# A change to a kernel

A Trainium2 kernel in raw Bass. Each change is traced through the code before it is run; then its result is given, and at the end why.

## The inputs

From the reference program:

~~~python
D_MODEL = 1024
BATCH = 1
SEQ = 256
DEPTH = 2
N_MIXERS = 2
N_META = 16
D_FF = 2816
CONV_WIDTH = 3
HEAD_DIM = 64
V_DIM = 2 * HEAD_DIM
N_HEADS = D_MODEL // (2 * HEAD_DIM)
ROT_DIM = HEAD_DIM // 4
ROPE_THETA = 500000.0
Q_BLOCK = 128
FRONT_PAD = Q_BLOCK - N_META
N_CONV_LAYERS = (DEPTH + N_MIXERS - 1) // N_MIXERS
N_ATTN_LAYERS = DEPTH // N_MIXERS
NORM_EPS = 1e-6
SUBLN_EPS = 1e-5
NEG_INF = -1e30
DEPTH_2 = 1
HEAD_DIM_2 = 128
DSA_HEADS = 4
MOBA_HEADS = 4
IDX_HEADS = 8
IDX_DIM = 64
DSA_TOPK_MAX = 256
MOBA_BLOCK = 256
MOBA_TOPK = 3
D_FF_2 = -(-8 * D_MODEL // 768) * 256
ROPE_THETA_2 = 10000.0
EPS = 1e-6
NEG = -1e30
DSA_Q_BLOCK = 128
MOBA_Q_BLOCK = 32
DSA_W = DSA_HEADS * HEAD_DIM_2
MOBA_W = MOBA_HEADS * HEAD_DIM_2
IN_SIZES = (DSA_W, DSA_W, DSA_W, IDX_HEADS * IDX_DIM, IDX_DIM, IDX_HEADS,
            MOBA_W, MOBA_W, MOBA_W, D_MODEL, D_MODEL)
IN_W = sum(IN_SIZES)
N_MOD = 6
_drawn_inputs = setup_inputs
def setup_inputs(seed=0):
    out = dict(first_inputs(seed))
    for name, value in second_inputs(seed + 1).items():
        if name != "x":
            out[name + "_2"] = value
    return out
def setup_inputs(seed=0):
    import zlib
    import numpy as np
    out = dict(_drawn_inputs(seed))
    spreads = {}
    factors = {'attn_subln_g': 4.648,
     'ln_ffn2': 3.121,
     'b_mod_2': 3.16,
     'g_mix_norm_2': 8.0,
     'g_ffn_norm_2': 6.875,
     'g_q_dsa_2': 8.0,
     'g_k_dsa_2': 8.0,
     'g_q_moba_2': 8.0,
     'g_k_moba_2': 8.0}
    for name, (base, spread) in spreads.items():
        noise = np.random.default_rng([zlib.crc32(name.encode()), seed]).standard_normal(out[name].shape)
        drawn = base * np.exp(spread * noise) if base else spread * noise
        out[name] = __import__('jax').numpy.asarray(drawn.astype(out[name].dtype))
    for name, factor in factors.items():
        out[name] = (out[name] * factor).astype(out[name].dtype)
    return out
~~~

## The kernel

This version passes the check below. Parts that the changes do not touch are left out, as marked.

~~~python
import math
from contextlib import ExitStack
import numpy as np
import concourse.bass as bass
from concourse import mybir
F32, F32R, BF16 = mybir.dt.float32, mybir.dt.float32r, mybir.dt.bfloat16
ACT = mybir.ActivationFunctionType
ALU = mybir.AluOpType
AX = mybir.AxisListType
P = 128
D = 1024
KT = D // P
SEQ, META = 256, 16
TOK = SEQ + META
# ... lines 15 to 18 left out
GROUP = 4
# ... lines 20 to 48 left out
class Stage:
    def __init__(self, plan, name, units, tiles, tokens, k_outer, quad_banks=False, tail=False):
        self.name, self.units, self.tiles, self.T = name, units, tiles, tokens
        self.cols = SEQ + 2 if name == "gate_up" and plan["u"] > N_SHIFTED else tokens
        self.u0, self.t0 = plan["u"], plan["t"]
# ... lines 54 to 66 left out
        for n in range(units):
# ... lines 68 to 80 left out
            if last:
                done += 8 if k_outer else GROUP
# ... lines 83 to 86 left out
    def evicted(self, t):
        return t - self.e_shift
    def tile(self, g):
        if self.name != "w_in":
            return self.t0 + GROUP * g
        return self.t0 + GROUP * (g + 1 if g == 0 else g + 1 - ROW_GROUPS)
    def bank(self, t):
        first = 2 * GROUP if self.name == "w_in" else GROUP
        return (t - self.t0) % 4 if self.quad and t >= self.t0 + first else (t + self.shift) % 8
def build(nc, w_units, mod_units, x_in, vectors, constants, tables2, out):
    ctx = ExitStack()
    with ctx:
# ... lines 99 to 107 left out
        for layer in range(2):
# ... lines 109 to 115 left out
            else:
                stage("qkv", "qkv", 12, 24, TOK, False, True)
# ... lines 118 to 121 left out
        plan["shift"] = GROUP
# ... lines 123 to 131 left out
        for key, n_silu, n_event, n_tiles, x in (
                (("up", 0), 11, 11, FT, 8), ("conv_in", 0, 4, 8, 8), (("up", 1), 11, 11, FT, 8),
                (("up", 2), 11, 11, FT, 8), ("qkv", 0, 4, 8, 8), (("up", 3), 11, 11, FT, 8),
# ... lines 135 to 155 left out
        qk1 = at("qk1", free1 + 4 * TOK * 4, [P, 2, 4, TOK])
# ... lines 157 to 160 left out
        KB = 1024
# ... lines 162 to 168 left out
        gates = at("gates", 32 * KB, [P, 16, SEQ])
# ... lines 170 to 226 left out
        ps = ctx.enter_context(nc.psum_tensor("ps", [P, 8, 512], F32))
# ... lines 228 to 233 left out
        S = {n: sem(n) for n in (
            "hi_ready", "lo_ready", "hi_piece", "lo_piece", "eps_ready", "warm_ready", "warmed", "weights_used", "tile_done", "tile_evicted",
# ... lines 236 to 254 left out
        QK_GROUP, V_GROUP = (0, 2, 3, 5), (1, 4)
        ROW_BANKS = ((0, 1), (2, 3))
        ROW_V, ROW_QK = (0, 3), (1, 2, 4, 5)
        ROW_GAIN, ROW_ROOTS = (2, 3, 0, 1), (0, 1, 3, 4)
        def end_of(st):
            return st.u0 + st.units
# ... lines 261 to 268 left out
        def _(sp):
# ... lines 270 to 274 left out
            first_row = stages["w_in"].u0 + FIRST_ROW
# ... lines 276 to 289 left out
        def _(gp):
# ... lines 291 to 294 left out
            for u in range(MOD_UNITS):
# ... lines 296 to 299 left out
                if u == 3 * MOD_PER:
                    gp.wait_ge(S["x_ready"], X0["qkv"] + 1)
# ... lines 302 to 311 left out
        def _(pe):
            c = Count()
            def three_pass(dst, slot, col, hi, lo, start, stop):
                wh, wl = w_hi[:, slot, col:col + P], w_lo[:, slot, col:col + P]
                pe.matmul(dst, wh, hi, start=start, stop=False)
                pe.matmul(dst, wh, lo, start=False, stop=False)
                return pe.matmul(dst, wl, hi, start=False, stop=stop)
            def hi_passes(dst, slot, col, hi):
                pe.matmul(dst, w_hi[:, slot, col:col + P], hi, start=True, stop=False)
                pe.matmul(dst, w_lo[:, slot, col:col + P], hi, start=False, stop=False)
            def wait_bank(st, t, shift=0):
                n = st.evicted(t - (3 if st.quad else 7))
                if t < st.t0 + 8:
                    if st.after_tail:
                        return
                    if st.first_fresh:
                        n = st.evicted(st.t0)
                elif st.name == "w_in" and t < st.t0 + 3 * GROUP:
                    m = t - st.t0 - 2 * GROUP
                    rows_free(ROW_GROUPS - 2 + m // 2, m % 2)
                    return
                pe.wait_ge(S["tile_evicted"], n + shift)
# ... lines 334 to 342 left out
            def group(st, g, xs, i=0, x_base=None, bank_busy=None, between=None, halves=(0, 1)):
                for half in halves:
                    u = st.u0 + 2 * g + half + (1 if st.name == "w_in" else 0)
                    in_pieces = st.u0 == 0 and g == 0 and half == 0
                    if not in_pieces:
                        pe.wait_ge(S["lo_ready"], u + 1 + 4 * i)
                    for kk in range(4):
                        k = 4 * half + kk
                        hi_first = x_base is not None and k == 0 and st.u0 > 0
                        if hi_first:
                            pe.wait_ge(S["x_hi_ready"], x_base + 1)
                            for m in range(GROUP):
# ... lines 355 to 363 left out
                        if hi_first:
                            for m in range(GROUP):
# ... lines 366 to 368 left out
                        for m in range(0 if not hi_first else GROUP, GROUP):
# ... lines 370 to 374 left out
                            ins = three_pass(ps[:, st.bank(t), 0:st.cols], u % RING, (kk * GROUP + m) * P,
# ... lines 376 to 383 left out
            def paired(st, g, xs, bank_busy=None, between=None, halves=(0, 1)):
                for half in halves:
                    u = st.u0 + 2 * g + half + (1 if st.name == "w_in" else 0)
                    pe.wait_ge(S["lo_ready"], u + 1)
                    for n in range(8):
                        kk, pair = n % 4, n // 4
                        k = 4 * half + kk
                        for m in (2 * pair, 2 * pair + 1):
# ... lines 392 to 396 left out
                            ins = three_pass(ps[:, st.bank(t), 0:st.cols], u % RING, (kk * GROUP + m) * P,
# ... lines 398 to 405 left out
            def slab(st, xs, a_base, n, kk, tiles):
                u, k = st.u0 + n, 2 * n + kk
# ... lines 408 to 412 left out
            def k_outer(st, xs, a_base, done=(), done_units=0, busy=None):
                for n in range(st.units):
                    u = st.u0 + n
# ... lines 416 to 486 left out
            def group_0(st, x_base, part=None):
# ... lines 488 to 493 left out
                if st.u0 == 0:
# ... lines 495 to 502 left out
                group_0(st, x_base, part)
                spread(st.T, bank)
                c.up("rstd_kept")
                group(st, 1, (x_hi, x_lo), bank_busy=lambda m: wait_side(part, m))
            def gate_up(n, x_base, part=None):
                st = stages["up", n]
                first_groups(st, x_base, part)
                with pe.Fori(0, 4) as i:
                    group(st, 2, (x_hi, x_lo), i)
                    group(st, 3, (x_hi, x_lo), i)
                group(st, 10, (x_hi, x_lo))
            pe.wait_ge(S["warm_ready"], 1)
            for n in range(WARM):
                ins = pe.matmul(ps[:, 0, 0:TOK], ident_b[:, :], mask[:, :], start=True, stop=True)
            ins.then_inc(S["warmed"], 1)
            gate_up(0, 0)
            k_outer(stages["down", 0], (a_hi, a_lo), A0["up", 0])
            conv = stages["conv_in"]
            stats(stages["down", 0], conv)
            first_groups(conv, X0["conv_in"], 0)
            with pe.Fori(0, 2) as i:
                group(conv, 2, (x_hi, x_lo), i)
                group(conv, 3, (x_hi, x_lo), i)
            k_outer(stages["conv_out"], (a_hi, a_lo), A0["conv_in"])
            stats(stages["conv_out"], stages["up", 1])
            gate_up(1, X0["up", 1])
            k_outer(stages["down", 1], (a_hi, a_lo), A0["up", 1])
            stats(stages["down", 1], stages["up", 2])
            gate_up(2, X0["up", 2], 1)
            k_outer(stages["down", 2], (a_hi, a_lo), A0["up", 2])
            qkv = stages["qkv"]
            stats(stages["down", 2], qkv)
            def bank7_free():
                for name, n in (("v_stored", c.now("turned")), ("rotation_read", c.now("rotated")),
                                ("head_std", c.now("head_sums")), ("act_in_ready", I0["qkv"] + c.now("head_spread"))):
                    if n:
                        pe.wait_ge(S[name], n)
            def turn(g, w):
                at_token = (0, META, META + P)[w]
                bank7_free()
                pe.wait_ge(S["tile_evicted"], qkv.evicted(qkv.t0 + GROUP * (V_GROUP[g] + 1)))
                for m in range(4):
                    ins = pe.transpose(ps[:, 7, m * P:(m + 1) * P], v1_T[:, m, at_token:at_token + P], ident)
                ins.then_inc(S["turned"], 1)
                c.up("turned")
            def rot(g, m, bank=7):
                if g == 0 and m == 0:
                    pe.wait_ge(rope1_loaded, 32)
                if bank == 7:
# ... lines 552 to 558 stand in the diff
                g, j, qt = s // 4, s // 2 % 2, s % 2
                n = META + P * (qt + 1)
                pe.wait_ge(S["qk_ready"], 4 * g + 2 + 2 * j)
                if s:
                    pe.wait_ge(S["probs_ready"], 2 * s)
                at_q = META + P * qt
                for comp in range(2):
                    rows = slice(64 * comp, 64 * comp + 64)
                    pe.matmul(ps[:, 4 + comp, 0:n], qk1[rows, g % 2, j, at_q:at_q + P],
                              qk1[rows, g % 2, 2 + j, 0:n], start=True, stop=False)
                for comp in range(2):
                    ins = pe.matmul(ps[:, 4 + comp, n - P:n], ident_b[:, :], mask[:, TOK - P:TOK], start=False, stop=True)
                ins.then_inc(S["scored"], 1)
                c.up("scored")
            def turn_p(s):
                pe.wait_ge(S["weights_ready"], c.up("weights_ready"))
                if s:
                    pe.wait_ge(S["head_sq"], s)
                for w, at_key in enumerate((0, META, META + P)[:s % 2 + 2]):
                    ins = pe.transpose(ps[:, 6, w * P:(w + 1) * P], pair_b[:, 0, at_key:at_key + P], ident)
                ins.then_inc(S["p_turned"], 1)
                c.up("p_turned")
            def values(s):
                pe.wait_ge(S["pT_ready"], s + 1)
                n = s % 2 + 2
                pe.wait_ge(S["v_stored"], 3 * (s // 8) + n)
                for w in range(n):
                    ins = pe.matmul(ps[:, 6, 3 * P:4 * P], v1[:, w, s // 2, :], pT1[:, w, :],
                                    start=w == 0, stop=w == n - 1)
                ins.then_inc(S["pv_done"], 1)
                c.up("pv_done")
            def head_sums(squares, bank, columns=range(8), last=7):
                for n in columns:
                    ins = pe.matmul(ps[:, bank, n:n + 1], squares[:, n // 2, (n % 2) * P:(n % 2) * P + P], ones[:, 0:1],
                                    start=True, stop=True)
                if columns[-1] == last:
                    ins.then_inc(S["head_sums"], 1)
                    c.up("head_sums")
            def head_spread(heads, banks):
                pe.wait_ge(S["head_columns"], c.now("head_sums"))
                for h, bank in zip(heads, (b for b in banks for _ in range(2))):
                    for half in range(2):
                        n = 2 * h + half
                        ins = pe.matmul(ps[:, bank, (n % 4) * P:(n % 4) * P + P],
                                        head_col[:, 8 + n:9 + n].broadcast_to([P, P]), ident, start=True, stop=True)
                ins.then_inc(S["head_spread"], 1)
                c.up("head_spread")
            def subln_sums(half, columns=range(8), last=7):
                bank7_free()
# ... lines 608 to 615 left out
            group_0(qkv, X0["qkv"], 2)
            spread(TOK, side_bank(qkv))
            c.up("rstd_kept")
            paired(qkv, 1, xs, bank_busy=lambda m: wait_side(2, m), between={
                1: [lambda: rot(0, 0)], 2: [lambda: rot(0, 2)], 3: [lambda: rot(0, 1)], 4: [lambda: rot(0, 3)],
                7: [lambda: scores(0)]})
            paired(qkv, 2, xs, between={
# ... lines 623 to 628 left out
            paired(qkv, 3, xs, between={
# ... lines 630 to 633 left out
            paired(qkv, 4, xs, between={
# ... lines 635 to 640 left out
            paired(qkv, 5, xs, between={
# ... lines 642 to 653 left out
            def early_slab(k):
                pe.wait_ge(S["tile_evicted"], attn_out.evicted(attn_out.t0))
                slab(attn_out, a_in, A0["qkv"], k // 2, k % 2, early)
            def late_tile(i):
# ... lines 658 to 664 left out
                else:
                    pe.wait_ge(S["act_in_ready"], I0["qkv"] + 4)
                for k in range(6):
                    u = attn_out.u0 + k // 2
# ... lines 669 to 672 left out
            def last_unit():
                u = attn_out.u0 + 3
                pe.wait_ge(S["lo_ready"], u + 1)
                for m in range(8):
                    for k in (6, 7):
                        if m == 0:
                            pe.wait_ge(S["a_ready"], A0["qkv"] + k + 1)
# ... lines 680 to 722 left out
            def small_group():
                u = w_in.u0
# ... lines 725 to 742 left out
            def key_and_weights():
                pe.wait_ge(S["tile_evicted"], w_in.evicted(w_in.t0 + GROUP))
# ... lines 745 to 754 left out
            def rotate_qi(r):
                pe.wait_ge(S["tile_evicted"], w_in.evicted(w_in.t0 + GROUP * 2))
# ... lines 757 to 769 left out
            def turn_tab(n):
                bank7_free()
                pe.wait_ge(S["tab_scaled"], n + 1)
                for comp in range(2):
                    for qt in range(2):
                        at_col = (2 * comp + qt) * P
                        ins = pe.transpose(ps[:, 7, at_col:at_col + P], gates[:, 2 * n + comp, qt * P:(qt + 1) * P], ident)
# ... lines 777 to 785 left out
            def rows(j, between):
                for half in range(2):
                    u = w_in.u0 + FIRST_ROW + 2 * j + half
# ... lines 789 to 792 left out
                    for n, (kk, qt) in enumerate(order):
                        k = 4 * half + kk
                        wh, wl = (w[:, u % RING, 4 * P * kk:4 * P * (kk + 1)] for w in (w_hi, w_lo))
                        if k == 0 and j == 0:
                            pe.wait_ge(S["tile_evicted"], w_in.evicted(w_in.t0 + GROUP))
# ... lines 798 to 803 left out
                        dst = ps[:, ROW_BANKS[j % 2][qt], :]
                        xh, xl = (x[:, k, qt * P:(qt + 1) * P] for x in (x_hi, x_lo))
                        pe.matmul(dst, xh, wh, start=k == 0, stop=False)
                        pe.matmul(dst, xl, wh, start=False, stop=False)
                        ins = pe.matmul(dst, xh, wl, start=False, stop=k == KT - 1)
# ... lines 809 to 815 left out
            def first_gates(between):
                u = w_in.u0 + 15
                pe.wait_ge(S["lo_ready"], u + 1)
                for n in range(8):
                    k, pair = n % 4, n // 4
                    for m in (2 * pair, 2 * pair + 1):
# ... lines 822 to 824 left out
                        ins = three_pass(ps[:, w_in.bank(t), 0:SEQ], u % RING, (k * GROUP + m) * P,
# ... lines 826 to 830 left out
            def scores2(s):
                which, pair, qt = s // 4, s // 2 % 2, s % 2
# ... lines 833 to 840 left out
                for comp in range(2):
                    head = 2 * pair + comp
# ... lines 843 to 858 left out
            def values2(s):
                which, pair, n = s // 4, s // 2 % 2, s % 2 + 1
# ... lines 861 to 864 left out
                for comp in range(2):
                    for kt in range(n):
                        ins = pe.matmul(ps[:, 7, comp * P:comp * P + P], v[:, kt, 2 * pair + comp, :],
# ... lines 868 to 905 left out
        def _(dve):
# ... lines 907 to 916 left out
            def split_to(u_end):
                while nxt[0] < min(u_end, n_units):
                    if quarters[0]:
                        low_piece(4 - quarters[0])
                    else:
                        low_part(nxt[0])
                        nxt[0] += 1
# ... lines 924 to 934 left out
            def low_half():
                low_piece(2 if quarters[0] % 2 == 0 else 1)
            def bcast(row, T, n=2):
                return row[:, 0:T].unsqueeze(1).broadcast_to([P, n, T])
            def gated_eviction(n, g, i=0):
                st = stages["up", n]
                T, t, e = st.T, st.t0 + GROUP * g, E0["up", n] + g
# ... lines 942 to 947 left out
                dve.tensor_tensor(gate, ps[:, b:b + 2, 0:C], bcast(rstd, C), ALU.mult).then_inc(S["tile_evicted"], 2)
                dve.wait_ge(S["tile_done"], t + 4 + 8 * i)
                dve.tensor_tensor(up, ps[:, b + 2:b + 4, 0:C], bcast(rstd, C), ALU.mult).then_inc(S["tile_evicted"], 2)
                dve.wait_ge(S["tile_evicted"], st.evicted(t + 4) + 8 * i)
# ... lines 952 to 964 left out
            def gate_up(n):
                st = stages["up", n]
                for g in range(2):
                    split_to(st.u0 + 2 * g + 5)
                    gated_eviction(n, g)
                split_to(st.u0 + 9)
                with dve.Fori(0, 4) as i:
                    u = st.u0 + 9
# ... lines 973 to 978 left out
                nxt[0] = st.u0 + 25
# ... lines 980 to 1005 left out
            def down(n, mod_work=iter(())):
                st = stages["down", n]
                for n, u in enumerate(range(nxt[0], end_of(st) + 1)):
                    if n in (0, 1, 3, 4, 6, 7):
                        next(mod_work, None)
                    split_to(u + 1)
# ... lines 1012 to 1034 left out
            def tail(st, gain, nx, next_gain, shift=None, normed=True):
                T = st.T
                off = TOK - T
                split_to(nx.u0 + (1 if st is stages["attn_out"] else 2))
# ... lines 1039 to 1055 left out
            def update_and_prepare(T, off, gain, next_gain, shift, normed, nx, update=True, spread=None, src=None, between=None):
# ... lines 1057 to 1061 left out
                for m in range(8 + 2):
# ... lines 1063 to 1072 left out
                    if update and m < 8:
                        if normed:
                            scaled = pair_a[:, m % 2, 0:T]
                            dve.wait_ge(S["vec_chain"], n_v + m + 1)
                        else:
                            scaled = ps[:, src.bank(src.t0 + m), 0:T]
                            dve.wait_ge(S["tile_done"], src.t0 + m + 1)
                        dve.scalar_tensor_tensor(h[:, m, off:off + T], scaled, gain[:, m:m + 1], h[:, m, off:off + T],
# ... lines 1081 to 1113 left out
            def before_evictions(nx, part=None):
                split_to(nx.u0 + 4)
                root(nx.T, between=lambda: split_to(nx.u0 + 5))
# ... lines 1117 to 1122 left out
                split_to(nx.u0 + 5)
# ... lines 1124 to 1153 left out
            split_to(2)
# ... lines 1155 to 1166 left out
            split_to(3)
# ... lines 1168 to 1176 left out
            for g in range(6):
                split_to(conv.u0 + 2 * g + 5)
                t = conv.t0 + GROUP * g
                b = t % 8
                if g < 4:
                    for q, dst in enumerate((pair_a, pair_b)):
                        dve.wait_ge(S["tile_done"], t + 2 + 2 * q)
                        dve.tensor_tensor(dst[:, :, :], ps[:, b + 2 * q:b + 2 * q + 2, 0:TOK], bcast(rstd, TOK),
                                          ALU.mult).then_inc(S["tile_evicted"], 2)
                    dve.wait_ge(S["tile_evicted"], conv.evicted(t + 4))
                    chain(dve.tensor_tensor(pair_a[:, :, :], pair_a[:, :, :], pair_b[:, :, :], ALU.mult))
                    taps = [V_CONV + 8 * j + 2 * g for j in range(3)]
                    for back in range(3):
                        for m in range(2):
                            y, w = f[:, 2 * g + m, back:TOK], vec[:, taps[2 - back] + m:taps[2 - back] + m + 1]
                            if back == 0:
                                ins = dve.tensor_scalar(y, pair_a[:, m, :], w, None, ALU.mult)
                            else:
                                ins = dve.scalar_tensor_tensor(y, pair_a[:, m, 0:TOK - back], w, y, ALU.mult, ALU.add)
                            if m == 0:
                                ins.then_inc(S["vec_chain"], 1)
                                c.up("vec_chain")
                            else:
                                chain(ins)
                else:
                    for q, dst in enumerate((pair_a, pair_b)):
                        k = 4 * (g - 4) + 2 * q
                        e = E0["conv_in"] + 2 * (g - 4) + q
                        dve.wait_ge(S["tile_done"], t + 2 + 2 * q)
                        if g == 5:
                            dve.wait_ge(S["a_ready"], A0["conv_in"] + 2 * q + 2)
                        dve.tensor_tensor(dst[:, :, :], ps[:, b + 2 * q:b + 2 * q + 2, 0:TOK], bcast(rstd, TOK),
                                          ALU.mult).then_inc(S["tile_evicted"], 2)
                        dve.wait_ge(S["tile_evicted"], conv.evicted(t + 2 + 2 * q))
                        dve.tensor_tensor(dst[:, :, :], dst[:, :, :], f[:, k:k + 2, :], ALU.mult)\
                           .then_inc(S["act_in_ready"], 1)
                    for q, src in enumerate((pair_a, pair_b)):
                        k = 4 * (g - 4) + 2 * q
                        dve.wait_ge(S["a_hi_ready"], E0["conv_in"] + 2 * (g - 4) + q + 1)
                        dve.tensor_tensor(a_lo[:, k:k + 2, 0:TOK], src[:, :, :], a_hi[:, k:k + 2, 0:TOK].bitcast(F32),
                                          ALU.subtract).then_inc(S["a_ready"], 2)
            tail(stages["conv_out"], ln(0, 3), stages["up", 1], ln(0, 4))
            before_evictions(stages["up", 1])
            gate_up(1)
            down(1, mod_part(1))
            up2 = stages["up", 2]
            tail(stages["down", 1], g_out[:, 8:16], up2, ln(1, 0))
            before_evictions(up2, part=1)
            gate_up(2)
            down(2, mod_part(2))
# ... lines 1227 to 1235 stand in the diff
                        ins = dve.tensor_tensor(dst[:, m:m + 2, :], ps[:, b:b + 2, 0:T], bcast(rstd, T), ALU.mult)
# ... lines 1237 to 1243 stand in the diff
                col = small[:, s % 4, :]
                dve.wait_ge(S["scored"], s + 1)
                chain(dve.tensor_reduce(col[:, 0:2], ps[:, 4:6, 0:n], AX.X, ALU.max))
                if by is None:
                    ins = dve.tensor_scalar(col[:, 2:4], col[:, 0:2], -scale, None, ALU.mult)
                else:
                    ins = dve.scalar_tensor_tensor(col[:, 2:4], col[:, 0:2], -1.0, by, ALU.mult, ALU.mult)
                ins.then_inc(S["max_ready"], 1)
            def factors():
                s = c.now("weights_ready")
                c.up("weights_ready")
                col = small[:, s % 4, :]
                dve.wait_ge(S["probs_ready"], 2 * s + 2)
                chain(dve.reciprocal(col[:, 6:8], col[:, 4:6]))
                return col
            def peak(s):
                maxima(META + P * (s % 2 + 1), 64 ** -0.5)
            def combine(s):
                n = META + P * (s % 2 + 1)
                col = factors()
                chain(dve.tensor_scalar(pair_a[:, 1, 0:n], pair_a[:, 1, 0:n], col[:, 7:8], lam[:, 5:6], ALU.mult, ALU.mult))
                if s:
                    dve.wait_ge(S["p_turned"], s)
                dve.scalar_tensor_tensor(pair_b[:, 0, 0:n], pair_a[:, 0, 0:n], col[:, 6:7], pair_a[:, 1, 0:n],
                                         ALU.mult, ALU.subtract).then_inc(S["weights_ready"], 1)
                c.up("p_turned")
            def rope(g, m, bank=7):
                x, turned = qk1[:, g % 2, m, :], f[:, 4 + m, :]
                if g == 0 and m == 0:
                    dve.wait_ge(rope1_loaded, 32)
                dve.wait_ge(S["rotated"], c.up("rotated"))
                dve.tensor_tensor(turned, ps[:, bank, 0:TOK], sin1, ALU.mult).then_inc(S["rotation_read"], 1)
                dve.tensor_tensor(x, x, cos1, ALU.mult).then_inc(S["vec_chain"], 1)
                dve.wait_ge(S["rotation_read"], c.up("rotation_read"))
                dve.wait_ge(S["vec_chain"], c.up("vec_chain"))
                dve.tensor_tensor(x, x, turned, ALU.add).then_inc(S["qk_ready"], 1)
            def head_roots(first=0, last=7):
                dve.wait_ge(S["head_std"], c.up("head_std"))
                dve.reciprocal(head_col[:, 8 + first:9 + last], head_col[:, first:last + 1]).then_inc(S["head_columns"], 1)
            def subln(r, bank=7):
                x = o1[:, 2 * r:2 * r + 2, :].rearrange("p a n -> p (a n)")
                dve.wait_ge(S["head_spread"], c.up("head_spread"))
                dve.scalar_tensor_tensor(x, x, g_out[:, 48:49], ps[:, bank, :], ALU.mult, ALU.mult)\
                   .then_inc(S["act_in_ready"], 1)
            def subln_lo(r):
                heads = slice(2 * r, 2 * r + 2)
# ... lines 1290 to 1297 stand in the diff
            low_half()
            rope(0, 2)
            rope(0, 1)
            low_half()
            rope(0, 3)
            low_half()
            evict4(qkv, V_GROUP[0], v1_T[:, :, :], TOK, True)
            peak(0)
            low_half()
            combine(0)
            peak(1)
            low_half()
            combine(1)
# ... lines 1311 to 1320 stand in the diff
            rope(1, 2)
            rope(1, 1)
            rope(1, 3)
# ... lines 1324 to 1332 stand in the diff
            rope(2, 0)
            combine(6)
            low_half()
            peak(7)
            rope(2, 2)
            combine(7)
            rope(2, 1)
            low_half()
            rope(2, 3)
            low_half()
            dve.wait_ge(S["turned"], 3)
            evict4(qkv, V_GROUP[1], v1_T[:, :, :], TOK, True)
            peak(8)
            head_roots()
            low_half()
            combine(8)
            peak(9)
            low_half()
            combine(9)
# ... lines 1352 to 1363 stand in the diff
            peak(12)
            head_roots(0, 3)
            rope(3, 1)
            combine(12)
            low_half()
            peak(13)
            rope(3, 3)
            combine(13)
            peak(14)
            subln(2)
            combine(14)
            subln_lo(2)
            peak(15)
            low_half()
            combine(15)
            low_half()
            head_roots(4, 7)
            subln(3)
            subln_lo(3)
            tail(stages["attn_out"], ln(1, 3), stages["up", 3], ln(1, 4))
            before_evictions(stages["up", 3])
            gate_up(3)
            down(3, mod_part(3))
            w_in = stages["w_in"]
            second_gains(0)
            tail(stages["down", 3], g_out[:, 24:32], w_in, gain2[:, 0:8], shift=mod[:, 0:8])
            def rotation(dst, which, x, r=None):
                cos, sin = tab[:, 2 * which, :], tab[:, 2 * which + 1, :]
                dve.wait_ge(S["rotated"], c.up("rotated"))
                if r is None:
                    swapped = ps[:, 3, 0:SEQ]
                else:
                    x, dst = x[:, 2 * r:2 * r + 2, :], dst[:, 2 * r:2 * r + 2, :]
                    cos, sin = bcast(cos, SEQ), bcast(sin, SEQ)
                    swapped = ps[:, 7, :].rearrange("p (a n) -> p a n", a=2)
                ins = dve.tensor_tensor(dst, swapped, sin, ALU.mult)
                if r is None:
                    for qt in range(2):
                        ins = dve.tensor_scalar(wi[:, qt, :], ps[:, 3, SEQ + qt * P:SEQ + qt * P + 8], IDX_SCALE,
                                                None, ALU.mult)
                ins.then_inc(S["rotation_read"], 1)
                dve.tensor_tensor(x, x, cos, ALU.mult).then_inc(S["vec_chain"], 1)
                dve.wait_ge(S["rotation_read"], c.up("rotation_read"))
                dve.wait_ge(S["vec_chain"], c.up("vec_chain"))
                dve.tensor_tensor(x, x, dst, ALU.add).then_inc(S["roped"], 1)
                c.up("roped")
            def idx_add(r):
                qt, heads = ((0, range(8)), (1, range(4)), (1, range(4, 8)))[r]
# ... lines 1412 to 1427 left out
                    chain(dve.match_replace(x, top8[:, :], x, TAKEN))
            def select(qt):
                n = P * (qt + 1)
                x = score[:, qt, 0:n]
                chain(dve.tensor_scalar(x, x, TAKEN / 2, NEG, ALU.is_gt, ALU.mult))
                dve.tensor_tensor(sel[:, qt, 0:n], x, mask[:, META + P - P * qt:META + P - P * qt + n],
                                  ALU.add).then_inc(S["sel_ready"], 1)
            def scale_tables():
                for n in range(4):
                    dve.tensor_scalar(gates[:, 2 * n:2 * n + 2, :], tab[:, 0:2, :], vec[:, V_GQK + ROW_GAIN[n]:V_GQK + ROW_GAIN[n] + 1],
                                      None, ALU.mult).then_inc(S["tab_scaled"], 1)
            def row_roots(n, qt=None):
                first, end = (0, 8) if qt is None else (4 * qt, 4 * qt + 4)
                dve.wait_ge(S["head_std"], c.up("head_std"))
                dst = q_col[:, n // 2, :] if n % 2 == 0 else head_col[:, 8 + first:8 + end]
                dve.reciprocal(dst, head_col[:, first:end]).then_inc(S["head_columns"], 1)
            def row_rope(n, qt):
                if n % 2 == 0:
                    j = ROW_QK[n]
                    src = ps[:, ROW_BANKS[j % 2][qt], :].rearrange("p (a n) -> p a n", a=HEADS2)
                    dve.wait_ge(S["row_sums"], 2 * n + qt + 1)
                else:
                    src = row_k[:, qt, :, :]
                    dve.wait_ge(S["row_scaled"], n - 1 + qt + 1)
                dve.wait_ge(S["tab_stored"], 4)
                if n or qt:
                    dve.wait_ge(S["row_roped"], 2 * n + qt)
                straight, crossed, dst = row_parts[:, 0, :, :], row_parts[:, 1, :, :], row_out[:, qt, :, :]
                cos, sin = (bcast(row_tab[:, n, comp, qt, :], P, HEADS2) for comp in range(2))
                dve.tensor_tensor(straight, src, cos, ALU.mult).then_inc(S["vec_chain"], 1)
                dve.tensor_tensor(crossed, src, sin, ALU.mult).then_inc(S["row_products"], 1)
                dve.wait_ge(S["vec_chain"], c.up("vec_chain"))
                dve.wait_ge(S["row_products"], c.up("row_products"))
                if n:
                    dve.wait_ge(S["rows_turned"], 2 * n - 2 + qt + 1)
                half = P // 2
                dve.tensor_tensor(dst[:, :, 0:half], straight[:, :, 0:half], crossed[:, :, half:P], ALU.subtract)
                dve.tensor_tensor(dst[:, :, half:P], straight[:, :, half:P], crossed[:, :, 0:half], ALU.add)\
                   .then_inc(S["row_roped"], 1)
            def peak2(s):
                first = 4 * (s % 2) + 2 * (s // 2 % 2)
                maxima(P * (s % 2 + 1), None, q_col[:, s // 4, first:first + 2])
            def normalise(s):
                n = P * (s % 2 + 1)
                col = factors()
                dve.wait_ge(S["p_turned"], c.now("p_turned"))
                for comp in range(2):
                    ins = dve.tensor_scalar(pair_b[:, comp, 0:n], pair_a[:, comp, 0:n], col[:, 6 + comp:7 + comp],
# ... lines 1476 to 1483 stand in the diff
            dve.wait_ge(S["tile_done"], w_in.t0 + 4)
            dve.tensor_copy(ki[:, :], ps[:, 0, 0:SEQ])
            dve.tensor_copy(wi_T[:, :], ps[:, 1, 0:SEQ]).then_inc(S["tile_evicted"], 4)
            dve.wait_ge(S["tile_evicted"], w_in.evicted(w_in.t0 + 4))
            split_to(u0 + 5)
            dve.wait_ge(tables_loaded, 16)
            rotation(work1[:, 0, :], 1, ki[:, :])
            scale_tables()
            split_to(u0 + 6)
            store(0, qi)
            rotation(work1, 1, qi, 0)
            low_half()
            rotation(work1, 1, qi, 1)
            low_half()
            idx_add(0)
            low_half()
            low_half()
            idx_add(1)
            low_half()
            low_half()
            idx_add(2)
            take_best(0, TOPK // 8 - 3)
            row_rope(0, 0)
            low_half()
            row_rope(0, 1)
            low_half()
            row_roots(0)
            low_half()
            take_best(0, 3)
            low_half()
            row_roots(1, 0)
            row_rope(1, 0)
            row_roots(1, 1)
            low_half()
            row_rope(1, 1)
            low_half()
            take_best(1, 2)
            low_half()
            low_half()
            peak2(0)
            low_half()
            normalise(0)
            peak2(1)
            low_half()
            normalise(1)
            take_best(1, 1)
            peak2(2)
            low_half()
            normalise(2)
            peak2(3)
            low_half()
            normalise(3)
            row_rope(2, 0)
            low_half()
            row_rope(2, 1)
            low_half()
            row_roots(2)
            low_half()
            take_best(1, 2)
            low_half()
            row_roots(3, 0)
            row_rope(3, 0)
            row_roots(3, 1)
            low_half()
            row_rope(3, 1)
            low_half()
            take_best(1, TOPK // 8 - 5)
            for qt in range(2):
                select(qt)
            low_half()
            store(7, gates[:, 0:4, :])
            low_half()
            low_half()
            peak2(4)
            normalise(4)
            peak2(5)
            low_half()
            normalise(5)
# ... lines 1562 to 1578 stand in the diff
            dve.wait_ge(S["gate_ready"], 4)
            for m in range(0, 8, 2):
                t = dsa.t0 + m
                dve.wait_ge(S["tile_done"], t + 2)
                dve.tensor_tensor(gates[:, m:m + 2, :], ps[:, dsa.bank(t):dsa.bank(t) + 2, 0:SEQ], gates[:, m:m + 2, :],
                                  ALU.mult).then_inc(S["tile_evicted"], 2)
            split_to(end_of(moba) + 2)
            for n in range(4 + 2):
                if n < 4:
                    m = 2 * n
                    t = moba.t0 + m
                    dve.wait_ge(S["tile_done"], t + 2)
                    dve.tensor_tensor(gates[:, 8 + m:10 + m, :], ps[:, moba.bank(t):moba.bank(t) + 2, 0:SEQ], gates[:, 8 + m:10 + m, :],
                                      ALU.mult).then_inc(S["tile_evicted"], 2)
                if 1 <= n < 5:
                    m = 2 * (n - 1)
                    dve.wait_ge(S["tile_evicted"], moba.evicted(moba.t0 + m + 2))
                    dve.tensor_tensor(gates[:, m:m + 2, :], gates[:, m:m + 2, :], gates[:, 8 + m:10 + m, :],
                                      ALU.add).then_inc(S["act_in_ready"], 1)
                if n >= 2:
                    m = 2 * (n - 2)
                    dve.wait_ge(S["a_hi_ready"], E0["br"] + n - 2 + 1)
                    dve.tensor_tensor(z_lo[:, m:m + 2, :], gates[:, m:m + 2, :], z_hi[:, m:m + 2, :].bitcast(F32),
                                      ALU.subtract).then_inc(S["a_ready"], 2)
            second_gains(1)
            shift_columns(mod[:, 24:32])
            tail(w_out, mod[:, 16:24], stages["up", 4], gain2[:, 8:16], normed=False)
            before_evictions(stages["up", 4])
            gate_up(4)
            down(4)
            last = stages["down", 4]
            for m in range(8):
                dve.wait_ge(S["tile_done"], last.t0 + m + 1)
                dve.scalar_tensor_tensor(h[:, m, META:TOK], ps[:, last.bank(last.t0 + m), 0:SEQ], mod[:, 40 + m:41 + m],
                                         h[:, m, META:TOK], ALU.mult, ALU.add).then_inc(S["h_ready"], 1)
        @block.scalar
        def _(act):
            c = Count()
            nxt = [0]
            def high_part(u, i=0):
                act.wait_ge(raw_loaded[u % RING], 16 * (u // RING + 1) + 16 * i)
                if u >= RING:
                    name, n = used_by[u - RING]
                    act.wait_ge(S[name], n + (8 if name == "tile_done" else 2) * i)
                act.activation(w_hi[:, u % RING, :], raw[:, u % RING, :], ACT.Copy).then_inc(S["hi_ready"], 1)
            quarters = [0]
            def high_piece():
                u, first = nxt[0], quarters[0]
# ... lines 1627 to 1635 left out
            def split_to(u_end):
                while nxt[0] < min(u_end, n_units):
                    high_part(nxt[0])
                    nxt[0] += 1
            def gated(n, g, i=0):
                st = stages["up", n]
                T, t = st.T, st.t0 + GROUP * g
                act.wait_ge(S["tile_evicted"], st.evicted(t + 2) + 8 * i)
# ... lines 1644 to 1652 left out
            def gate_up(n):
                st = stages["up", n]
                for g in range(2):
                    split_to(st.u0 + 2 * g + 5)
                    gated(n, g)
                split_to(st.u0 + 9)
                with act.Fori(0, 4) as i:
                    u = st.u0 + 9
# ... lines 1661 to 1666 left out
                nxt[0] = st.u0 + 25
# ... lines 1668 to 1678 left out
            def tail(st, nx, next_gain, full=False, normed=True):
                T = st.T
                off = TOK - T
                split_to(nx.u0 + (1 if st is stages["attn_out"] else 2))
# ... lines 1683 to 1694 left out
            def prepare(T, off, next_gain, full, bank, hi=x_hi, update=True, split_after=None):
                for m in range(8):
# ... lines 1697 to 1702 left out
                    if m == split_after:
                        split_to(1)
# ... lines 1705 to 1710 left out
            def before_evictions(nx, bank):
                split_to(nx.u0 + 5)
# ... lines 1713 to 1739 left out
            split_to(2)
# ... lines 1741 to 1746 left out
            split_to(3)
# ... lines 1748 to 1755 left out
            for g in range(6):
                split_to(conv.u0 + 2 * g + 5)
# ... lines 1758 to 1762 left out
            up1, up2, qkv, up3, w_in = (stages["up", 1], stages["up", 2], stages["qkv"], stages["up", 3], stages["w_in"])
# ... lines 1764 to 1769 left out
            tail(stages["down", 2], qkv, ln(1, 2))
            before_evictions(qkv, side_bank(qkv))
# ... lines 1772 to 1807 left out
            def subln_hi(r):
                heads = slice(2 * r, 2 * r + 2)
                act.wait_ge(S["act_in_ready"], I0["qkv"] + r + 1)
                act.activation(a_hi_s[:, heads, :], o1[:, heads, :], ACT.Copy).then_inc(S["a_hi_ready"], 1)
            def split():
                split_to(nxt[0] + 1)
# ... lines 1814 to 1912 left out
            def store_rows(n, qt):
                dst = qkv2[("q_b", "k_b", "q_a", "k_a")[n]]
                act.wait_ge(S["rows_turned"], 2 * n + qt + 1)
                act.activation(dst[:, :, qt * P:(qt + 1) * P], ps[:, 7, :].rearrange("p (a n) -> p a n", a=HEADS2),
# ... lines 1917 to 1921 left out
            def relu(r):
# ... lines 1923 to 1925 left out
                dst = (work1, work2)[r % 2][:, :, :].rearrange("p (b a) n -> p b (a n)", b=2)
                act.activation(dst, ps[:, 4:6, :], ACT.Relu).then_inc(S["idx_relu"], 1)
# ... lines 1928 to 1951 left out
            split_to(w_in.u0 + 6)
# ... lines 1953 to 2035 left out
            for k in range(4):
                act.wait_ge(S["tile_evicted"], w_in.evicted(w_in.t0 + GROUP * (k + 3)))
                act.activation(gates[:, 4 * k:4 * k + 4, :], gates[:, 4 * k:4 * k + 4, :], ACT.Sigmoid)\
                   .then_inc(S["gate_ready"], 1)
            dsa, moba = stages["br_dsa"], stages["br_moba"]
            split_to(end_of(dsa) + 3)
            split_to(end_of(moba) + 3)
            for m in range(0, 8, 2):
                act.wait_ge(S["act_in_ready"], I0["br"] + m // 2 + 1)
                act.activation(z_hi[:, m:m + 2, :], gates[:, m:m + 2, :], ACT.Copy).then_inc(S["a_hi_ready"], 1)
# ... lines 2046 to 2052 left out
            split_to(n_units)
# ... lines 2054 to 2086 left out
def _layout(a):
# ... lines 2088 to 2090 left out
    def pairs(w, starts):
# ... lines 2092 to 2094 left out
    def gate_up(w):
        return grouped(pairs(w, [s for g in range(FT // 2) for s in (256 * g, FF + 256 * g)]))
    units = []
    for i in range(2):
        units += [gate_up(a["ffn1_w_gu"][i]), k_outer(a["ffn1_w_down"][i])]
        if i == 0:
            w = a["conv_w_in"][0]
            units += [grouped(np.concatenate([pairs(w, [s for g in range(4) for s in (D + 256 * g, 2 * D + 256 * g)]),
                                              w[:, 0:D]], axis=1)),
                      k_outer(a["conv_w_out"][0])]
        else:
            w = a["attn_w_qkv"][0]
            v = 2 * D
            units += [grouped(pairs(w, [0, D, v, v + 256, 256, D + 256, 512, D + 512, v + 512, v + 768, 768, D + 768])),
# ... lines 2109 to 2146 left out
~~~

## The check

Each version is built for the chip and then run in the instruction-level simulator with its race detector on. The run must end, and the outputs must be finite and agree with the reference within bounds. A version can fail by a data race, a semaphore race, a deadlock, NaN or inf, wrong values, a read of memory that it has not written, or a refusal by the build. The simulator fills memory that was never written with NaN and refuses most reads of bytes that still belong to an earlier tile.

## Change 1, to the kernel above

~~~diff
--- before.py
+++ after.py
@@ -552,7 +552,7 @@
                     bank7_free()
                 else:
                     pe.wait_ge(S["probs_ready"], 2 * c.now("scored"))
-                pe.wait_ge(S["tile_evicted"], qkv.evicted(qkv.t0 + GROUP * (QK_GROUP[g] + 1)))
+                pe.wait_ge(S["tile_evicted"], qkv.evicted(qkv.t0 + GROUP * QK_GROUP[g] + (2 if m < 2 else 4)))
                 pe.matmul(ps[:, bank, 0:TOK], rot1, qk1[:, g % 2, m, :], start=True, stop=True).then_inc(S["rotated"], 1)
                 c.up("rotated")
             def scores(s):
@@ -1227,9 +1227,9 @@
             qkv = stages["qkv"]
             tail(stages["down", 2], g_out[:, 16:24], qkv, ln(1, 2))
             before_evictions(qkv, part=2)
-            def evict4(st, g, dst, T, scaled):
+            def evict4(st, g, dst, T, scaled, pairs=(0, 1)):
                 t = st.tile(g)
-                for m in (0, 2):
+                for m in (2 * pair for pair in pairs):
                     b = st.bank(t + m)
                     dve.wait_ge(S["tile_done"], t + m + 2)
                     if scaled:
@@ -1237,7 +1237,7 @@
                     else:
                         ins = dve.tensor_copy(dst[:, m:m + 2, :], ps[:, b:b + 2, 0:T])
                     ins.then_inc(S["tile_evicted"], 2)
-                dve.wait_ge(S["tile_evicted"], st.evicted(t + 4))
+                dve.wait_ge(S["tile_evicted"], st.evicted(t + 2 * pairs[-1] + 2))
             def maxima(n, scale, by=None):
                 s = c.now("scored")
                 c.up("scored")
@@ -1290,8 +1290,8 @@
                 dve.wait_ge(S["a_hi_ready"], E0["qkv"] + r + 1)
                 dve.tensor_tensor(a_lo_s[:, heads, :], o1[:, heads, :], a_hi_s[:, heads, :].bitcast(F32),
                                   ALU.subtract).then_inc(S["a_ready"], 2)
-            def evict_qk(g):
-                evict4(qkv, QK_GROUP[g], qk1[:, g % 2, :, :], TOK, True)
+            def evict_qk(g, pairs=(0, 1)):
+                evict4(qkv, QK_GROUP[g], qk1[:, g % 2, :, :], TOK, True, pairs)
             evict_qk(0)
             low_half()
             rope(0, 0)
@@ -1311,10 +1311,11 @@
             peak(2)
             combine(2)
             peak(3)
-            low_half()
+            evict_qk(1, (0,))
             combine(3)
             low_half()
-            evict_qk(1)
+            evict_qk(1, (1,))
+            low_half()
             low_half()
             rope(1, 0)
             low_half()
@@ -1324,9 +1325,10 @@
             peak(4)
             low_half()
             combine(4)
+            evict_qk(2, (0,))
             peak(5)
             low_half()
-            evict_qk(2)
+            evict_qk(2, (1,))
             combine(5)
             low_half()
             peak(6)
@@ -1352,12 +1354,13 @@
             peak(10)
             combine(10)
             subln(0)
+            evict_qk(3, (0,))
             peak(11)
             low_half()
             subln(1)
             combine(11)
             subln_lo(0)
-            evict_qk(3)
+            evict_qk(3, (1,))
             rope(3, 0)
             rope(3, 2, bank=4)
             subln_lo(1)
@@ -1476,8 +1479,8 @@
                                             None, ALU.mult)
                 ins.then_inc(S["weights_ready"], 1)
                 c.up("p_turned")
-            def store(g, dst):
-                evict4(w_in, g, dst[:, :, :], SEQ, False)
+            def store(g, dst, pairs=(0, 1)):
+                evict4(w_in, g, dst[:, :, :], SEQ, False, pairs)
             u0 = w_in.u0
             split_to(u0 + 4)
             mod_evict(3, 2)
@@ -1562,17 +1565,21 @@
             peak2(6)
             low_half()
             normalise(6)
+            store(8, gates[:, 4:8, :], (0,))
             peak2(7)
-            store(8, gates[:, 4:8, :])
+            store(8, gates[:, 4:8, :], (1,))
             normalise(7)
+            split_to(u0 + 23)
+            store(9, gates[:, 8:12, :], (0,))
             split_to(u0 + 24)
-            store(9, gates[:, 8:12, :])
-            split_to(u0 + 26)
+            store(9, gates[:, 8:12, :], (1,))
+            split_to(u0 + 25)
             for which in range(2):
                 heads = slice(4 * which, 4 * which + 4)
                 dve.wait_ge(S["a_hi_ready"], E0["w_in"] + which + 1)
                 dve.tensor_tensor(o2_lo[:, heads, :], f[:, heads, 0:SEQ], o2_hi[:, heads, :].bitcast(F32),
                                   ALU.subtract).then_inc(S["a_ready"], 4)
+            split_to(u0 + 26)
             store(10, gates[:, 12:16, :])
             dsa, moba, w_out = stages["br_dsa"], stages["br_moba"], stages["w_out"]
             split_to(end_of(dsa) + 3)
~~~

### Trace

1. The hunks, in order.
 - `rot`: the `tile_evicted` wait drops from four tiles of group `QK_GROUP[g]` to two for m < 2; m = 2, 3 keep four. PE, bank 7 by default.
 - `evict4`: gains `pairs`; the loop covers m = 0 and/or 2, and the closing wait is `st.evicted(t + 2 * pairs[-1] + 2)`.
 - `evict_qk`: passes `pairs` on; target `qk1[:, g % 2]`.
 - DVE order: `evict_qk(1)`, `(2)` and `(3)` are each cut in two, the first half moved before `combine(3)`, `peak(5)` and `peak(11)`. One `low_half` moves later.
 - `store`: gains `pairs`; `store(8)` and `store(9)` are cut in two, with `split_to(u0 + 23)`, `24`, `25`, `26` spaced out. Target `gates`.

2. Arithmetic of `evict4`. With pairs (0,) the loop runs m = 0, waits `tile_done` t+2, increments `tile_evicted` by 2 and waits for evicted(t+2). With (1,) it runs m = 2, waits t+4 and ends at evicted(t+4). With the default it runs m = 0, 2 and ends at t+4, as before. Across the qkv calls the order is groups 0, 1, 2, 3, 4, 5, pair 0 before pair 1, all on DVE, so the running count still names tiles in order. The counts agree.

3. Does `rot` read only evicted data? It reads `qk1[:, g % 2, m, :]`. For m = 0 or 1 that is pair 0, and the wait is evicted(t0 + 4*QK_GROUP[g] + 2), the completion of that pair. For m = 2, 3 it is +4. The operand read is covered.

4. Does the weaker wait still cover what `rot` writes? The destination is `ps[:, bank, 0:TOK]`, bank 7 by default. The old wait also said that all four tiles of the group had left PSUM. The question is where those tiles live.
 `bank(t)` gives `(t - self.t0) % 4` only when `self.quad and t >= self.t0 + first`, with first = 4 for qkv. Groups 1 to 5 therefore use banks 0 to 3. Group 0 falls to `(t + self.shift) % 8`.
 Tiles before qkv: up 44, down 8, conv_in 24, conv_out 8, up 44, down 8, up 44, down 8, which is 188, and 188 % 8 = 4. `plan["shift"] = GROUP` is set after the layer loop, so the shift here should be 0; the initial value is in a left-out line. Group 0 is then in banks 4, 5, 6, 7, its tile m = 3 in bank 7.
 A cross-check: `wait_bank` for t < t0 + 8 either returns or waits for at most evicted(t - 3) or evicted(t0), so group 1 in banks 0 to 3 may start while group 0 is not evicted. That fits group 0 sitting in 4 to 7.

5. First trip by hand. PE runs `group_0(qkv, ...)`, then `spread`, then `paired(qkv, 1, ...)` with `1: [lambda: rot(0, 0)]`. In `rot(0, 0)`:
 - `pe.wait_ge(rope1_loaded, 32)`: a table load, unrelated to eviction.
 - `bank7_free()`: c.now of turned, rotated, head_sums and head_spread are all 0 at this point, so `if n` skips every wait.
 - `tile_evicted` >= evicted(t0 + 2): met when DVE finishes the m = 0 eviction, banks 4 and 5.
 - The matmul writes bank 7, columns 0 to 271.
 DVE meanwhile runs `evict_qk(0)`: m = 0 reads banks 4:6 and increments by 2; m = 2 then waits `tile_done` t0+4 and issues the `tensor_tensor` over `ps[:, 6:8, 0:272]`. Nothing makes the PE wait for that second instruction.

6. Could an earlier PE wait cover it? `paired` waits `lo_ready` for units u0+2 and u0+3, but `before_evictions` did `split_to(nx.u0 + 5)` before any eviction, so it holds already. The bank waits for tiles t0+4 and t0+5 ask at most evicted(t0 + 1) and evicted(t0 + 2). `wait_side(2, m)` has its body left out; its use is to guard the statistics bank, which was read before evictions began. No printed line raises the order to evicted(t0 + 4). DVE's `rope(0, 0)` waits `rotated`, but that orders DVE after PE and not the reverse.
 The consequence: the PE write of bank 7 with `start=True` is unordered with the DVE read of tile 3 from bank 7. The same columns are involved, so either the raw projection of k tile 3 is overwritten, or both engines meet in one bank and quadrant. The Trainium skill's PSUM page states that a TensorE write and a VectorE access to one bank and quadrant at once raise a collision, and the hardware does not arbitrate.

7. Later `rot` calls. `rot(0, 2)` waits +4. For g = 1, 2, 3 the groups are in banks 0 to 3, so bank 7 or bank 4 does not meet the eviction, and `bank7_free` covers the earlier users of bank 7, the `probs_ready` wait those of bank 4. Only g = 0, m = 0 is exposed; `rot(0, 1)` comes after `rot(0, 2)`.

8. `qk1` slot reuse. `evict_qk(2, (0,))` overwrites slot 0 after `peak(4)`, which saw `scored` >= 5; slot 0 is read by scores 0 to 3. `evict_qk(3, (0,))` overwrites slot 1 after `peak(10)`, `scored` >= 11; slot 1 is read by scores 4 to 7. Both are ordered.

9. Weights for the earlier evictions. Before `evict_qk(1, (0,))` six `low_half` calls add units u0+5 to u0+7, while group 2 needs u0+4 and u0+5. Before `evict_qk(2, (0,))` eleven calls reach u0+9; group 3 needs u0+7. Before `evict_qk(3, (0,))` eighteen calls reach u0+13; group 5 needs u0+11. No starvation from that side. Whether PE places `turn_p(3)`, `scores(6)` or `turn_p(11)` before the pair-0 tiles finish is in left-out `between` tables, so a deadlock there is neither shown nor excluded.

10. The `w_in` part. After `split_to(u0 + 6)` 29 `low_half` calls finish units up to u0+19 and half of u0+20. `store(8, (0,))` needs u0+17 and u0+18. `split_to(u0 + 23)` then covers groups 9 and 10, units 19 to 22. The later splits only delay units of `br_dsa` and `br_moba`, and `store(10)` needs none of them. ACT's sigmoid waits for whole groups, whose counts are unchanged.

11. Weighing. The unordered bank-7 access in `rot(0, 0)` is visible from the printed lines, and a race detector looks at ordering rather than luck of timing. It is met in group 0 of qkv, ahead of any possible deadlock in later groups. Wrong values could follow, but the race should be reported first. The remaining doubt is the left-out initial shift and the body of `wait_side`. The forecast is a data race on PSUM bank 7 between the rotation matmul and the eviction of group 0's second pair.

Verdict before the run: it fails with a data race (chance of passing: 8 in 100).

### Result

The version failed with a data race.

~~~text
PsumBankConflict: PSUM bank conflict (core 0): PE WRITE(ps) and the earlier DVE READ(ps) both use PSUM bank 7, partitions 0-31, and nothing orders them: the earlier instruction is DVE instruction #673 and engine PE is only synchronized with DVE instructions through #672.
Prior Instruction I-11294 : DVE TensorTensor out=[dt.float32@qk1_56_set+544:[[2176, 128], [1, 544]]] in=[dt.float32@ps_set+3072:[[4096, 128], [512, 2], [1, 272]], dt.float32@rstd_87_set:[[272, 128], [0, 2], [1, 272]]] op=AluOpType.mult  update:S[tile_evicted]+=2
Current Instruction I-4694 :  PE Matmult wait:S[tile_evicted]>=158 out=[dt.float32@ps_set+3584:[[4096, 128], [1, 272]]] in=[dt.float32@qk1_56_set:[[2176, 128], [1, 272]], dt.float32@tab1_60_set:[[672, 128], [1, 128]]] start_tensor_calc=True stop_tensor_calc=True tile_size=(128, 128) tile_position=(0, 0)  update:S[rotated]++1
~~~

## Trying a fix

Steps 5 and 6 found it: PE's matmul at `ps` offset 3584 (bank 7), waiting for 158, is `rot(0, 0)`; DVE #673, reading from 3072 (banks 6 and 7) into `qk1` +544, is group 0's second pair. Group 0 needs the four-tile wait back.

~~~diff
--- before.py
+++ after.py
@@ -553,5 +553,5 @@
                 else:
                     pe.wait_ge(S["probs_ready"], 2 * c.now("scored"))
-                pe.wait_ge(S["tile_evicted"], qkv.evicted(qkv.t0 + GROUP * QK_GROUP[g] + (2 if m < 2 else 4)))
+                pe.wait_ge(S["tile_evicted"], qkv.evicted(qkv.t0 + GROUP * QK_GROUP[g] + (2 if g and m < 2 else 4)))
                 pe.matmul(ps[:, bank, 0:TOK], rot1, qk1[:, g % 2, m, :], start=True, stop=True).then_inc(S["rotated"], 1)
                 c.up("rotated")
~~~

With `g == 0` every rotation waits for all four evictions, so the bank 7 write follows DVE #673, as before the change. Later groups lie in banks 0 to 3 and keep the shorter wait. The remaining risk is a deadlock that the race hid: `evict_qk(1, (0,))` now precedes `combine(3)`, and likewise later, while the left-out `between` tables decide when PE waits for those weights. A pass is somewhat likelier than not. Chance of passing: 69 in 100.

The patched version passed the check.

The run confirms that the restored order removes the race, and that the feared deadlock does not occur in this check; the patched version was not run on a chip. The patch cures the fault. It gives up only the early wait for group 0, where `rot(0, 0)` writes the bank still being read. Groups 2, 3 and 5 keep theirs, and the split evictions stay. No other printed place needs mending. That the later groups lie in banks 0 to 3 also rests on the left-out helper `stage`, which hands the quad flag to `Stage`; the message shows only group 0's banks, and the passed check agrees with that mapping.

## Why change 1 failed

The rule comes from the message and the Trainium skill's PSUM page: a TensorE write and a VectorE access to one bank and quadrant must be ordered. The old wait for four tiles protected two things, the operand in `qk1` and the destination `ps[:, bank, 0:TOK]`; the halved count covers only the operand.

A chip would be exposed too. The page says the hardware does not arbitrate and raises `PSUM_COLLISION`, with wrong reads, and the matmul could also overwrite tile 3 before it is read (not run).

The trace in hindsight. The forecast before the first run was right, and by the real cause. Steps 4 to 6 decided it. One statement in step 5 is false: `if n` does not skip every wait. The last entry is `I0["qkv"] + c.now("head_spread")`, and conv_in has already raised `act_in_ready`, so that base is likely not zero and a wait is issued. Earlier stages meet it, so the forecast does not change.

The 188 tiles of step 4 recount as stated.

Steps 4 and 6 leaned on the left-out initial shift and on `wait_side`. The message settles both: the banks it shows fit a shift of 0, and it finds no order of PE after the second eviction. The deadlock left open in step 9 does not occur in the patched version, which keeps the split evictions.

To carry over. When a semaphore wait is loosened because its operand is ready sooner, check separately whether the old count also freed the PSUM bank that the instruction writes, above all for a first group whose bank mapping differs from the later groups'.
